# A change to a kernel

A Trainium2 kernel in Tile. Each change is traced through the code before it is run; then its result is given, and at the end why.

## The inputs

From the reference program:

~~~python
D_MODEL = 2048
BATCH = 1
SEQ = 256
DEPTH = 1
D_MIX = D_MODEL
ATTN_WIDTH = D_MIX // 2
HGRN_WIDTH = D_MIX - ATTN_WIDTH
ATTN_HEAD_DIM = 128
N_ATTN_HEADS = ATTN_WIDTH // ATTN_HEAD_DIM
HGRN_HEAD_DIM = 128
N_HGRN_HEADS = HGRN_WIDTH // HGRN_HEAD_DIM
IN_COLS = 3 * ATTN_WIDTH + 4 * HGRN_WIDTH
MOBA_BLOCK = 256
MOBA_TOPK = 3
MOBA_Q_BLOCK = 64
HGRN_CHUNK = 64
N_GROUPS = 4
EXPERTS_PER_GROUP = 4
N_EXPERTS = N_GROUPS * EXPERTS_PER_GROUP
TOPK_IN_GROUP = 2
D_EXPERT = D_MODEL // 2
RMS_EPS = 1e-6
kernel_name = "hymba_moba_hgrn2_hmoe_block"
_drawn_inputs = setup_inputs
def setup_inputs(seed: int = 0) -> dict:
    key = jax.random.key(seed)
    ks = jax.random.split(key, 16)
    f32 = jnp.float32
    def nrm(k, shape, scale):
        return jax.random.normal(k, shape, f32) * scale
    return {
        "x": nrm(ks[0], (BATCH, SEQ, D_MODEL), 1.0),
        "norm_mix_g": 1.0 + nrm(ks[1], (DEPTH, D_MODEL), 0.02),
        "w_in": nrm(ks[2], (DEPTH, D_MODEL, IN_COLS), D_MODEL ** -0.5),
        "hgrn_lb_logits": nrm(ks[3], (DEPTH + 1, HGRN_WIDTH), 0.5),
        "hgrn_out_norm_g": 1.0 + nrm(ks[4], (DEPTH, HGRN_HEAD_DIM), 0.02),
        "w_out": nrm(ks[5], (DEPTH, D_MIX, D_MODEL), D_MIX ** -0.5),
        "norm_ffn_g": 1.0 + nrm(ks[6], (DEPTH, D_MODEL), 0.02),
        "w_group_router": nrm(ks[7], (DEPTH, D_MODEL, N_GROUPS), D_MODEL ** -0.5),
        "b_group_router": nrm(ks[8], (DEPTH, N_GROUPS), 0.01),
        "w_expert_router": nrm(ks[9], (DEPTH, N_GROUPS, D_MODEL, EXPERTS_PER_GROUP), D_MODEL ** -0.5),
        "b_expert_router": nrm(ks[10], (DEPTH, N_GROUPS, EXPERTS_PER_GROUP), 0.01),
        "w_gate": nrm(ks[11], (DEPTH, N_EXPERTS, D_MODEL, D_EXPERT), D_MODEL ** -0.5),
        "w_up": nrm(ks[12], (DEPTH, N_EXPERTS, D_MODEL, D_EXPERT), D_MODEL ** -0.5),
        "w_down": nrm(ks[13], (DEPTH, N_EXPERTS, D_EXPERT, D_MODEL), D_EXPERT ** -0.5),
        "final_norm_g": 1.0 + nrm(ks[14], (D_MODEL,), 0.02),
    }
def setup_inputs(seed=0):
    import zlib
    import numpy as np
    out = dict(_drawn_inputs(seed))
    spreads = {}
    factors = {'hgrn_out_norm_g': 3.393,
     'b_group_router': 6.41,
     'b_expert_router': 21.365,
     'final_norm_g': 7.759,
     'norm_ffn_g': 4.038}
    for name, (base, spread) in spreads.items():
        noise = np.random.default_rng([zlib.crc32(name.encode()), seed]).standard_normal(out[name].shape)
        drawn = base * np.exp(spread * noise) if base else spread * noise
        out[name] = __import__('jax').numpy.asarray(drawn.astype(out[name].dtype))
    for name, factor in factors.items():
        out[name] = (out[name] * factor).astype(out[name].dtype)
    return out
~~~

## The kernel

This version passes the check below. Parts that the changes do not touch are left out, as marked.

~~~python
from collections import deque
from contextlib import ExitStack
import concourse.bass as bass
import concourse.tile as tile
from concourse import mybir
from concourse.bass import ds
from concourse._compat import with_exitstack
F32 = mybir.dt.float32
F32R = mybir.dt.float32r
BF16 = mybir.dt.bfloat16
I32 = mybir.dt.int32
U8 = mybir.dt.uint8
AF = mybir.ActivationFunctionType
ALU = mybir.AluOpType
AX = mybir.AxisListType
PSUM = bass.MemoryType.PSUM
P = 128
T = 256
NT = 2
D = 2048
NC = D // P
H = 8
DH = 128
NG = 4
NE = 16
DE = 1024
CAP = 64
EPS = 1e-6
SCALE = DH ** -0.5
FAR = 1000.0
LEVELS = (1, 2, 4, 8, 16, 32, 64)
# ... lines 32 to 39 left out
):
    nc = tc.nc
    mm = nc.tensor.matmul
    V = nc.vector
    S = nc.scalar
    cst = ctx.enter_context(tc.tile_pool(name="cst", bufs=1, side="left"))
    xpool = ctx.enter_context(tc.tile_pool(name="xpool", bufs=1, side="left"))
    cm = tc.alloc_tile_pool(name="cm", bufs=1, side="right")
    arena = ctx.enter_context(tc.tile_pool(name="arena", bufs=1, side="left"))
    pm = tc.alloc_tile_pool(name="pm", bufs=1, space=PSUM)
    def area(s, shape, dtype=F32, name="ar"):
        return arena.tile(shape, dtype, name=name, tag=f"a{s}")
    def pair(s, name):
        t = area(s, [P, 2, 1024], name=name)
        return t[:, 0], t[:, 1]
    def pbig():
        return pm.tile([P, 1024], F32, name="pp", tag="pp", bufs=2)
    def psmall():
        return pm.tile([P, 512], F32, name="pw", tag="pw", bufs=3)
    w_in_v = w_in[0].rearrange("(c p) f -> p c f", p=P)
    w_out_v = w_out[0].rearrange("(c p) f -> p c f", p=P)
    in_cols = []
    for g in range(2):
        in_cols += [1024 + 512 * g, 512 * g, 2048 + 512 * g]
    for g in range(2):
        in_cols += [4096 + 512 * g, 3072 + 512 * g, 5120 + 512 * g, 6144 + 512 * g]
    wseq = [(w_in_v, c, col) for col in in_cols for c in range(0, NC, 4)]
    wseq += [(w_out_v, 8 * hf + c, 512 * b) for hf in range(2) for b in range(4)
             for c in range(0, 8, 4)]
    raws = {}
    lastraw = None
    def issue_raw(i):
        nonlocal lastraw
        if i < len(wseq):
            src, c, col = wseq[i]
            raw = area(17 + i % 2, [P, 4, 512], name="raw")
            lastraw = nc.sync.dma_start(out=raw, in_=src[:, c:c + 4, col:col + 512]).ins
            raws[i] = raw
    X = xpool.tile([P, NT, D], F32, name="X")
    xv = x[0].rearrange("(n p) d -> p n d", p=P)
    rows = cm.tile([48, P], F32, name="rows")
    S.dma_start(out=rows[0:16], in_=norm_mix_g.rearrange("o (c p) -> (o c) p", p=P))
    S.dma_start(out=rows[16:32], in_=norm_ffn_g.rearrange("o (c p) -> (o c) p", p=P))
    S.dma_start(out=rows[32:48], in_=hgrn_lb_logits.rearrange("a (h p) -> (a h) p", p=P))
    for hf in range(2):
        for n in range(NT):
            nc.sync.dma_start(out=X[:, n, hf * 1024:(hf + 1) * 1024],
                              in_=xv[:, n, hf * 1024:(hf + 1) * 1024])
        issue_raw(hf)
    ident = cst.tile([P, P], F32, name="ident")
    nc.gpsimd.memset(ident, 1.0)
    nc.gpsimd.affine_select(out=ident, in_=ident, compare_op=ALU.is_equal, fill=0.0,
                            base=0, pattern=[[-1, P]], channel_multiplier=1)
    ones_f = cm.tile([P, 1], F32, name="ones_f")
    nc.gpsimd.memset(ones_f, 1.0)
    masks = {}
    for m in LEVELS[:5]:
        nb = 64 // m
        mf = cm.tile([P, nb, m], F32, name="mf", tag="mf", bufs=2)
# ... lines 99 to 103 left out
        mk = cm.tile([P, nb, m], U8, name=f"mask{m}")
        nc.gpsimd.tensor_copy(mk, mf)
        masks[m] = mk
    dist0 = cm.tile([P, P], F32, name="dist0")
    dist1 = cm.tile([P, T], F32, name="dist1")
# ... lines 109 to 114 left out
    slot = cst.tile([P, P], F32, name="slot")
    nc.gpsimd.iota(slot.rearrange("p (a s) -> p a s", a=2), pattern=[[0, 2], [1, CAP]],
                   base=-int(FAR), channel_multiplier=0, allow_small_or_imprecise_dtypes=True)
    before = cst.tile([P, P], BF16, name="before")
# ... lines 119 to 121 left out
    ones = cst.tile([P, P], BF16, name="ones")
    nc.gpsimd.memset(ones, 1.0)
    fold = cst.tile([P, 20], F32, name="fold")
    nc.gpsimd.memset(fold, 0.0)
    for j in range(4):
        nc.gpsimd.affine_select(out=fold, in_=fold, compare_op=ALU.not_equal, fill=1.0,
                                base=-32 * j, pattern=[[-1, 20]], channel_multiplier=1)
    rev = cst.tile([P, 4], F32, name="rev")
    nc.gpsimd.iota(rev, pattern=[[-1, 4]], base=4, channel_multiplier=0,
                   allow_small_or_imprecise_dtypes=True)
    ssq = cst.tile([P, NT, 4], F32, name="ssq")
    rin = cm.tile([P, NT], F32, name="rin")
    def rstd(dst, src, width):
        V.tensor_scalar(dst, src, 1.0 / width, EPS, ALU.mult, ALU.add)
        V.reciprocal(dst, dst)
        S.activation(dst, dst, AF.Sqrt)
    hTh = [area(0 + i, [P, 8, T], F32R, name="hTh") for i in range(2)]
    hTl = [area(2 + i, [P, 8, T], F32R, name="hTl") for i in range(2)]
    oTh = [area(4 + i, [P, 8, T], F32R, name="oTh") for i in range(2)]
    oTl = [area(6 + i, [P, 8, T], F32R, name="oTl") for i in range(2)]
    cols = cst.tile([P, 48], F32, name="cols")
    pc = psmall()
    nc.tensor.transpose(pc[:, :48], rows, ident[:48, :48])
    V.tensor_copy(cols, pc[:, :48])
    gmix = cols[:, 0:16]
    gffn = cols[:, 16:32]
    bgq = deque()
    def step(k=1):
        while k and bgq:
            try:
                next(bgq[0])
                k -= 1
            except StopIteration:
                bgq.popleft()
    def drain():
        while bgq:
            step()
    pieces = [(e, kind, i) for e in range(NE) for kind in range(3) for i in range(8)]
    slots0 = [15, 16, 10]
    slots1 = [11, 0, 1, 2, 3, 12, 13, 9, 14, 8, 4, 6, 17, 18, 5, 7, 19, 20, 21]
    NSLOT = len(slots0) + len(slots1)
    loaded = {}
    nxt = 0
    def slot_of(idx):
        n0 = len(slots0)
        return slots0[idx] if idx < n0 else slots1[(idx - n0) % len(slots1)]
    def load():
        nonlocal nxt
        e, kind, i = pieces[nxt]
        wt = area(slot_of(nxt), [P, 2048], name="wt")
        if kind < 2:
            src = (w_gate, w_up)[kind][0, e].rearrange("(c p) f -> p c f", p=P)
            nc.sync.dma_start(out=wt.rearrange("p (a b) -> p a b", a=2),
                              in_=src[:, 2 * i:2 * i + 2, :])
        elif e < NE - 1:
            nc.sync.dma_start(out=wt, in_=w_down[0, e, i * P:(i + 1) * P, :])
        else:
            b, hf = i // 2, i % 2
            nc.sync.dma_start(
                out=wt.rearrange("p (a b) -> p a b", a=4),
                in_=w_down[0, e, hf * 512:hf * 512 + 512, b * 512:(b + 1) * 512].rearrange(
                    "(c p) f -> p c f", p=P))
        loaded[nxt] = wt
        nxt += 1
    unit = 0
    ahead = {12, 20, 100, 104}
    ahead |= {112 + u for u in (1, 3, 6, 8, 11, 13, 16, 18, 21, 23, 26, 30)}
    def units():
        nonlocal unit
        i = unit // 2
        raw = raws.pop(i)
        for hf in range(2):
            t = area(19 + unit % 3, [P, 2, 2, 512], F32R, name="whl")
            S.activation(t[:, 0], raw[:, 2 * hf:2 * hf + 2], AF.Copy)
            V.tensor_tensor(t[:, 1], raw[:, 2 * hf:2 * hf + 2], t[:, 0].bitcast(F32),
                            ALU.subtract)
            if hf == 1:
                issue_raw(i + 2)
            if unit in ahead:
                with tc.issue_after(lastraw):
                    load()
            unit += 1
            yield t[:, 0], t[:, 1]
    def proj_t(hook=None):
        pp = pbig()
        for c4 in range(0, NC, 4):
            for c2, (hi, lo) in enumerate(units()):
                c = c4 + 2 * c2
                if hook:
                    hook(c)
                for k in range(2):
                    ah, al = hTh[c // 8][:, c % 8 + k], hTl[c // 8][:, c % 8 + k]
                    for j in range(4):
                        cs = slice(j * P, (j + 1) * P)
                        o = pp[:, j * T:(j + 1) * T]
                        st = c == 0 and k == 0
                        sp = c == NC - 2 and k == 1
                        mm(o, hi[:, k, cs], ah, start=st and j % 2 == 0, stop=False,
                           skip_group_check=True)
                        mm(o, hi[:, k, cs], al, start=False, stop=False, skip_group_check=True)
                        mm(o, lo[:, k, cs], ah, start=False, stop=sp, skip_group_check=True)
                step()
        return pp.rearrange("p (h t) -> p h t", h=4)
    def proj_n(aTh, aTl, c0=0, c1=NC):
        pp = pbig().rearrange("p (n f) -> p n f", n=2)
        for c4 in range(c0, c1, 4):
            for c2, (hi, lo) in enumerate(units()):
                c = c4 + 2 * c2
                for k in range(2):
                    for n in range(NT):
                        ts = slice(n * P, (n + 1) * P)
                        ah, al = aTh[c // 8][:, c % 8 + k, ts], aTl[c // 8][:, c % 8 + k, ts]
                        st = c == c0 and k == 0
                        sp = c == c1 - 2 and k == 1
                        mm(pp[:, n], ah, hi[:, k], start=st, stop=False)
                        mm(pp[:, n], ah, lo[:, k], start=False, stop=False)
                        mm(pp[:, n], al, hi[:, k], start=False, stop=sp)
                step()
        return pp
    def h_chunks(c):
        pt = psmall().rearrange("p (k t) -> p k t", k=2)
        for k in range(2):
            for n in range(NT):
                nc.tensor.transpose(pt[:, k, n * P:(n + 1) * P],
                                    X[:, n, (c + k) * P:(c + k + 1) * P], ident)
        for k in range(2):
            dh, dl = hTh[c // 8][:, c % 8 + k], hTl[c // 8][:, c % 8 + k]
            S.activation(dh, pt[:, k], AF.Copy, scale=gmix[:, c + k:c + k + 1])
            V.scalar_tensor_tensor(dl, pt[:, k], gmix[:, c + k:c + k + 1], dh.bitcast(F32),
                                   ALU.mult, ALU.subtract)
    rB = cm.tile([P, T], F32, name="rB")
    dg = cm.tile([P, NT, P], F32, name="dg")
    lb = cm.tile([P, H], F32, name="lb")
    lbc = cm.tile([P, H], F32, name="lbc")
    gno = cm.tile([P, DH], F32, name="gno")
    bias = cst.tile([P, 20], F32, name="bias")
    wr = cm.tile([P, 4, 4, 32], F32, name="wr")
    nc.gpsimd.memset(wr, 0.0)
    gfr = cm.tile([P, 4, 4], F32, name="gfr")
    def early():
        for n in range(NT):
            for hf in range(2):
                for q in range(2):
                    i = 2 * hf + q
                    jk = cst.tile([P, 512], BF16, name="jk", tag="jk", bufs=1)
                    S.activation(jk, X[:, n, i * 512:(i + 1) * 512], AF.Square,
                                 accum_out=ssq[:, n, i:i + 1])
            yield
        V.tensor_reduce(rin, ssq, AX.X, ALU.add)
        rstd(rin, rin, D)
        yield
        for n in range(NT):
            V.tensor_scalar(dg[:, n], ident, rin[:, n:n + 1], None, ALU.mult)
        pr_ = psmall()
        mm(pr_[:, :T], ones_f.to_broadcast([P, P]), dg.rearrange("p n t -> p (n t)"), start=True, stop=True)
        V.tensor_copy(rB, pr_[:, :T])
        yield
        lbm = cm.tile([P, H], F32, name="lbm")
        lbe = cm.tile([P, 2, H], F32, name="lbe")
        V.tensor_tensor(lbm, cols[:, 32:40], cols[:, 40:48], ALU.max)
        for a in range(2):
            V.tensor_tensor(lbe[:, a], cols[:, 32 + 8 * a:40 + 8 * a], lbm, ALU.subtract)
        S.activation(lbe, lbe, AF.Exp)
        V.tensor_tensor(lbm, lbe[:, 0], lbe[:, 1], ALU.add)
        V.reciprocal(lbm, lbm)
        V.tensor_tensor(lb, lbe[:, 0], lbm, ALU.mult)
        V.tensor_scalar(lbc, lb, -1.0, 1.0, ALU.mult, ALU.add)
        yield
        with tc.issue_after(lastraw):
            nc.sync.dma_start(out=gno, in_=hgrn_out_norm_g[0:1, :].to_broadcast([P, DH]))
            nc.sync.dma_start(out=bias[:, :NE], in_=b_expert_router.rearrange(
                "o g e -> o (g e)").to_broadcast([P, NE]))
            nc.sync.dma_start(out=bias[:, NE:],
                              in_=b_group_router[0:1, :].to_broadcast([P, NG]))
            nc.sync.dma_start(out=gfr, in_=norm_ffn_g[0].rearrange("(b p j) -> p b j", p=P, j=4))
        yield
        for b in range(4):
            with tc.issue_after(lastraw):
                nc.sync.dma_start(out=wr[:, b, :, NE:NE + NG],
                                  in_=w_group_router[0, b * 512:(b + 1) * 512, :].rearrange(
                                      "(p j) g -> p j g", j=4))
                for g in range(NG):
                    nc.sync.dma_start(
                        out=wr[:, b, :, 4 * g:4 * g + 4],
                        in_=w_expert_router[0, g, b * 512:(b + 1) * 512, :].rearrange(
                            "(p j) e -> p j e", j=4))
            yield
        V.tensor_tensor(wr, wr, gfr.unsqueeze(3).to_broadcast([P, 4, 4, 32]), ALU.mult)
        yield
    rBh = rB.unsqueeze(1).to_broadcast([P, 4, T])
    def hgrn(f, k, q, AT, sc, later):
        for h2 in range(2):
            pa = psmall().rearrange("p (a t) -> p a t", a=4)
            for a in range(4):
                h, n = 2 * h2 + a // 2, a % 2
                ts = slice(n * P, (n + 1) * P)
                mm(pa[:, a], k[:, h, ts], q[:, h, ts], start=True, stop=True)
            V.tensor_tensor(AT[:, 2 * h2:2 * h2 + 2].rearrange("p h n t -> p (h n) t"), pa,
                            ident.unsqueeze(1).to_broadcast([P, 4, P]), ALU.mult)
        V.tensor_tensor(q, q, f, ALU.mult)
        yield
        G = f
        go = 0
        for m in LEVELS:
# ... lines 326 to 346 left out
            if m < 64:
# ... lines 348 to 351 left out
                G = G2
# ... lines 353 to 372 left out
        os_ = cm.tile([P, NT, 4], F32, name="os", tag="os", bufs=2)
        for n in range(NT):
# ... lines 375 to 381 left out
            for h in range(4):
                jk = cm.tile([P, DH], BF16, name="jko", tag="jko", bufs=2)
# ... lines 384 to 392 left out
    def gate_out(g, sg, later):
        og = later["o"]
        V.tensor_tensor(og, og, sg.rearrange("p n (h e) -> p n h e", h=4), ALU.mult)
        yield
        for h2 in range(2):
            pt = psmall().rearrange("p (h t) -> p h t", h=2)
            for k in range(2):
                for n in range(NT):
                    nc.tensor.transpose(pt[:, k, n * P:(n + 1) * P], og[:, n, 2 * h2 + k], ident)
            cs = slice(4 * g + 2 * h2, 4 * g + 2 * h2 + 2)
            S.activation(oTh[1][:, cs], pt, AF.Copy)
            V.tensor_tensor(oTl[1][:, cs], pt, oTh[1][:, cs].bitcast(F32), ALU.subtract)
            yield
    def attention(g, qT, kT, s1, sc, later):
# ... lines 407 to 423 left out
        mx = cm.tile([P, 8], F32, name="mx", tag="mx", bufs=2)
        sm = cm.tile([P, 8], F32, name="sm", tag="sm", bufs=2)
# ... lines 426 to 463 left out
    def heads(t):
        return t.rearrange("p (h t) -> p h t", h=4)
    def tiles(t):
        return t.rearrange("p (n f) -> p n f", n=NT)
    def att_block(g, a, hook=None):
        later = {}
        kT, qT = map(heads, pair(a[0], "kq"))
        vA, s1 = pair(a[1], "vs")
        vA, s1 = tiles(vA), heads(s1)
        ps = proj_t(hook)
        V.tensor_tensor(kT, ps, rBh, ALU.mult)
        ps = proj_t()
        V.tensor_tensor(qT, ps, rBh, ALU.mult)
        bgq.append(attention(g, qT, kT, s1, area(a[2], [P, 2048], name="asc"), later))
        ps = proj_n(hTh, hTl)
        for n in range(NT):
            S.activation(vA[:, n], ps[:, n], AF.Copy, scale=rin[:, n:n + 1])
        later["vA"] = vA
    def rec_block(g, a):
        later = {}
        f, k = map(heads, pair(a[0], "fk"))
        ps = proj_t()
        V.tensor_tensor(f, ps, rBh, ALU.mult)
        S.activation(f, f, AF.Sigmoid)
        for h in range(4):
            hh = 4 * g + h
            V.tensor_scalar(f[:, h], f[:, h], lbc[:, hh:hh + 1], lb[:, hh:hh + 1],
                            ALU.mult, ALU.add)
        V.tensor_scalar(k, f, -1.0, 1.0, ALU.mult, ALU.add)
        ps = proj_t()
        q, qs = map(heads, pair(a[1], "qq"))
        V.tensor_tensor(q, ps, rBh, ALU.mult)
        S.activation(qs, q, AF.Sigmoid)
        V.tensor_tensor(q, q, qs, ALU.mult)
        AT, vv = pair(a[2], "av")
        AT = AT.rearrange("p (h n t) -> p h n t", h=4, n=NT)
        vv = tiles(vv)
        o, sg = pair(a[3], "os")
        later["o_"] = o.rearrange("p (n h e) -> p n h e", n=NT, h=4)
        bgq.append(hgrn(f, k, q, AT, area(a[4], [P, 1536], name="rsc"), later))
        ps = proj_n(hTh, hTl)
        for n in range(NT):
            S.activation(vv[:, n], ps[:, n], AF.Copy, scale=rin[:, n:n + 1])
        later["vv"] = vv
        ps = proj_n(hTh, hTl)
        sg = tiles(sg)
        for n in range(NT):
            S.activation(sg[:, n], ps[:, n], AF.Sigmoid, scale=rin[:, n:n + 1])
            V.scalar_tensor_tensor(sg[:, n], ps[:, n], rin[:, n:n + 1], sg[:, n],
                                   ALU.mult, ALU.mult)
        bgq.append(gate_out(g, sg, later))
    bgq.append(early())
    att_block(0, (8, 9, 10), h_chunks)
    att_block(1, (11, 12, 13))
    rec_block(0, (14, 8, 9, 10, 11))
    rec_block(1, (12, 13, 14, 8, 9))
    pl = pm.tile([P, T], F32, name="pl")
    x2 = X
    def out_block(b, pp, last):
        bs = slice(b * 512, (b + 1) * 512)
        for n in range(NT):
            V.tensor_tensor(x2[:, n, bs], x2[:, n, bs], pp[:, n], ALU.add)
            if last:
                jk = cst.tile([P, 512], BF16, name="jk", tag="jk", bufs=1)
                S.activation(jk, x2[:, n, bs], AF.Square, accum_out=ssq[:, n, b:b + 1])
        yield
        if not last:
            return
        for n in range(NT):
            xT = cm.tile([P, 4, P], F32, name="xT")
            pt = psmall().rearrange("p (j t) -> p j t", j=4)
            for j in range(4):
                nc.tensor.transpose(
                    pt[:, j], x2[:, n, bs].rearrange("p (q j) -> p j q", j=4)[:, j], ident)
            V.tensor_copy(xT, pt)
            yield
            for j in range(4):
                mm(pl[32 * j:32 * j + 32, n * P:(n + 1) * P], wr[:, b, j], xT[:, j],
                   start=b == 0 and n == 0, stop=b == 3, skip_group_check=True)
            yield
    for hf in range(2):
        for b in range(4):
            pp = proj_n(oTh, oTl, 8 * hf, 8 * hf + 8)
            bgq.append(out_block(b, pp, hf == 1))
    drain()
    while nxt < NSLOT:
        load()
    lt = dg.rearrange("p n t -> p (n t)")
    V.tensor_copy(lt, pl)
    plt = psmall()[:, :40].rearrange("p (n e) -> p n e", n=NT)
    for n in range(NT):
        mm(plt[:, n], lt[:, n * P:(n + 1) * P], fold, start=True, stop=True)
    r2 = cst.tile([P, NT], F32, name="r2")
    V.tensor_reduce(r2, ssq, AX.X, ALU.add)
    rstd(r2, r2, D)
    Z = cst.tile([P, 5, NT, 4], F32, name="Z")
    for n in range(NT):
        V.scalar_tensor_tensor(Z[:, :, n], plt[:, n].rearrange("p (g e) -> p g e", g=5),
                               r2[:, n:n + 1], bias.rearrange("p (g e) -> p g e", g=5),
                               ALU.mult, ALU.add)
    def first_max(dst, src, m, tmp, vm, k):
        V.tensor_reduce(m, src, AX.X, ALU.max)
        V.tensor_tensor(tmp, src, m.unsqueeze(2).to_broadcast([P, k, 4]), ALU.is_equal)
        V.tensor_tensor(tmp, tmp, rev.unsqueeze(1).to_broadcast([P, k, 4]), ALU.mult)
        V.tensor_reduce(vm, tmp, AX.X, ALU.max)
        V.tensor_tensor(dst, tmp, vm.unsqueeze(2).to_broadcast([P, k, 4]), ALU.is_equal)
    Zf = Z.rearrange("p g n e -> p (g n) e")
    ma = cst.tile([P, 10], F32, name="ma")
    mb = cst.tile([P, 8], F32, name="mb")
    vm = cst.tile([P, 10], F32, name="vm")
    tmp = cst.tile([P, 10, 4], F32, name="tmp")
    M1 = cst.tile([P, 10, 4], F32, name="M1")
    M2 = cst.tile([P, 8, 4], F32, name="M2")
    E2 = cst.tile([P, 8, 4], F32, name="E2")
# ... lines 578 to 585 left out
    selb = cst.tile([P, 4, NT, 4], BF16, name="selb")
# ... lines 587 to 593 left out
    rk = cst.tile([P, NT, 4, 4], F32, name="rk")
# ... lines 595 to 597 left out
    gs = cst.tile([P, NT], F32, name="gs")
    fac = cst.tile([P, 8], F32, name="fac")
    comb = cst.tile([P, 4, NT, 4], F32, name="comb")
    over = cst.tile([P, NT, 4, 4], F32, name="over")
    cmax = cst.tile([P, 1], F32, name="cmax")
    cmaxi = cst.tile([1, 1], I32, name="cmaxi")
    def weights_of_routes():
        V.tensor_reduce(gs, Zf[:, 8:10], AX.X, ALU.add)
        V.reciprocal(gs, gs)
        V.tensor_tensor(gs, gs, ma[:, 8:10], ALU.mult)
        V.tensor_tensor(fac, ma[:, 0:8], mb, ALU.add)
        V.reciprocal(fac, fac)
        facv = fac.rearrange("p (g n) -> p g n", g=4)
        V.tensor_tensor(facv, facv, gs.unsqueeze(1).to_broadcast([P, 4, NT]), ALU.mult)
        V.tensor_tensor(E2, Zf[:, 0:8], M2, ALU.mult)
        V.tensor_tensor(E2, E2, fac.unsqueeze(2).to_broadcast([P, 8, 4]), ALU.mult)
        V.tensor_tensor(comb, E2.rearrange("p (g n) e -> p g n e", g=4), gm, ALU.mult)
        for n in range(NT):
            V.scalar_tensor_tensor(over[:, n], pr[:, n], float(CAP), comb[:, :, n],
                                   ALU.is_ge, ALU.mult)
        V.tensor_reduce(cmax, pr[:, 2].rearrange("p g e -> p (g e)"), AX.X, ALU.max)
        V.tensor_copy(cmaxi, cmax[:1])
    weights_of_routes()
    cm.release()
    pm.release()
    mp = tc.alloc_tile_pool(name="mp", bufs=1, side="right")
    pq = tc.alloc_tile_pool(name="pq", bufs=1, space=PSUM)
    def advance():
        if nxt < len(pieces):
            load()
    def piece(e, kind, i):
        return loaded.pop((e * 3 + kind) * 8 + i)
    def pscr(tag="psc"):
        return pq.tile([P, 512], F32, name=tag, tag=tag, bufs=2)
    def gather(e):
        pg = mp.tile([P, NT, CAP], F32, name="pg")
        for n in range(NT):
            V.tensor_scalar(pg[:, n], slot[:, :CAP], rk[:, n, e:e + 1], r2[:, n:n + 1],
                            ALU.is_equal, ALU.mult)
        xn = mp.tile([P, 2, 512], F32, name="xn")
        for j in range(2):
            ps = pscr()
            for n in range(NT):
                for z in range(2):
                    b = 2 * j + z
                    mm(ps[64 * z:64 * z + 64], pg[:, n], x2[:, n, b * 512:(b + 1) * 512],
                       start=n == 0, stop=n == 1)
            S.activation(xn[:, j], ps, AF.Copy)
        xg = mp.tile([P, NC, CAP], F32, name="xg")
        for j in range(2):
            pt = pscr("pt").rearrange("p (q z s) -> p q z s", q=4, z=2)
            for q in range(4):
                nc.tensor.transpose(pt[:, q].rearrange("p z s -> p (z s)"),
                                    xn[:, j, q * P:(q + 1) * P], ident)
            for z in range(2):
                c0 = (2 * j + z) * 4
                V.tensor_tensor(xg[:, c0:c0 + 4], pt[:, :, z],
                                gffn[:, c0:c0 + 4].unsqueeze(2).to_broadcast([P, 4, CAP]),
                                ALU.mult)
        return xg
    def scatter_matrix(e):
        pcm = mp.tile([P, NT, P], F32, name="pcm")
        for n in range(NT):
            V.tensor_scalar(pcm[:, n], slot, rk[:, n, e:e + 1], comb[:, e // 4, n, e % 4:e % 4 + 1],
                            ALU.is_equal, ALU.mult)
        pt = pscr("pt").rearrange("p (n s) -> p n s", n=4)
        for n in range(NT):
            nc.tensor.transpose(pt[:, n], pcm[:, n], ident)
        pT = mp.tile([P, NT, P], F32, name="pT")
        V.tensor_copy(pT, pt[:, 0:2])
        return pT
    acc = [None, None]
    def scatter(e, pT, osb):
        for blk in range(4):
            lo = 64 * (blk % 2)
            bs = slice(blk * 512, (blk + 1) * 512)
            for n in range(NT):
                ps = pscr()
                mm(ps, pT[lo:lo + 64, n], osb[lo:lo + 64, blk // 2], start=True, stop=True)
                V.tensor_tensor(acc[n][:, bs], x2[:, n, bs] if e == 0 else acc[n][:, bs], ps,
                                ALU.add)
    def stream(ps, xg, e, kind):
        for i in range(8):
            wt = piece(e, kind, i)
            for k in range(2):
                c = 2 * i + k
                for z in range(2):
                    o = k * 1024 + z * 512
                    mm(ps[64 * z:64 * z + 64], xg[:, c], wt[:, o:o + 512],
                       start=c == 0, stop=c == NC - 1)
            advance()
    out_v = out[0].rearrange("(n p) d -> p n d", p=P)
    fs = cst.tile([P, NT, 4], F32, name="fs")
    rf = cst.tile([P, NT], F32, name="rf")
    xg = gather(0)
    pend = None
    work = None
    for e in range(NE):
        ga = pq.tile([P, 512], F32, name="ga")
        up = pq.tile([P, 512], F32, name="up")
        stream(ga, xg, e, 0)
        stream(up, xg, e, 1)
        if e == 0:
            for n in range(NT):
                acc[n] = area(slots0[n], [P, D], name=f"acc{n}")
            work = area(slots0[2], [P, 2048], name="work")
            osb = work[:, 0:1024].rearrange("p (j f) -> p j f", j=2)
            hid = work[:, 1024:1536]
            hT = work[:, 1536:2048].rearrange("p (j s) -> p j s", j=4)
        S.activation(hid, ga, AF.Silu)
        V.tensor_tensor(hid, hid, up, ALU.mult)
        if pend is not None:
            scatter(*pend)
        pT = scatter_matrix(e)
        if e + 1 < NE:
            xg = gather(e + 1)
        pt = pscr("pt").rearrange("p (j s) -> p j s", j=4)
# ... lines 715 to 717 left out
        pd = pq.tile([P, 2, 512], F32, name="pd")
        if e < NE - 1:
            for i in range(8):
                wt = piece(e, 2, i)
                z, j = i // 4, i % 4
                for blk in range(4):
                    lo = 64 * (blk % 2)
                    mm(pd[lo:lo + 64, blk // 2], hT[:, j, z * 64:z * 64 + 64],
                       wt[:, blk * 512:(blk + 1) * 512], start=i == 0, stop=i == 7)
                advance()
            S.activation(osb, pd, AF.Copy)
            pend = (e, pT, osb)
    base = (NE - 1) * 24
    sl = [slot_of(base + i) for i in (3, 0, 1)]
    gf = area(sl[0], [P, D], name="gf")
    y = [area(sl[1 + n], [P, D], name=f"y{n}") for n in range(NT)]
    nc.gpsimd.dma_start(out=gf, in_=final_norm_g.rearrange("(o d) -> o d", o=1)
                        .to_broadcast([P, D]))
    osl = osb.rearrange("p j (k f) -> p (j k) f", k=2)
    for b in range(4):
        for hf in range(2):
            wt = piece(NE - 1, 2, 2 * b + hf).rearrange("p (c f) -> p c f", c=4)
            for j in range(4):
                for z in range(2):
                    mm(pd[64 * z:64 * z + 64, b % 2, 0:256], hT[:, j, hf * 64:hf * 64 + 64],
                       wt[:, j, z * 256:(z + 1) * 256], start=hf == 0 and j == 0,
                       stop=hf == 1 and j == 3)
        S.activation(osl[:, b], pd[:, b % 2, 0:256], AF.Copy)
        bs = slice(b * 512, (b + 1) * 512)
# ... lines 747 to 755 left out
        for n in range(NT):
            jk = cst.tile([P, 512], BF16, name="jk", tag="jk", bufs=1)
# ... lines 758 to 762 left out
    for hf in range(2):
# ... lines 764 to 766 left out
        for n in range(NT):
            nc.sync.dma_start(out=out_v[:, n, hs], in_=y[n][:, hs])
    pq.release()
    mp.release()
    overv = over.rearrange("p n g e -> p n (g e)")
    nover = nc.values_load(cmaxi[:1, :1], min_val=0, max_val=T)
    with tc.If(nover > CAP):
        with tc.tile_pool(name="ovp", bufs=1, space=PSUM) as ovp:
            free = [s for s in range(NSLOT) if s not in slots0 + sl]
            h2T = [area(free.pop(), [P, 8, T], name="h2T") for _ in range(2)]
            oc = cst.tile([P, NT], F32, name="oc")
            for n in range(NT):
                xs = area(free.pop(), [P, D], name="xs")
                V.tensor_scalar(xs, x2[:, n], r2[:, n:n + 1], None, ALU.mult)
                for c in range(NC):
                    pt = ovp.tile([P, P], F32, name="pt", tag="pt", bufs=2)
                    nc.tensor.transpose(pt, xs[:, c * P:(c + 1) * P], ident)
                    V.tensor_scalar(h2T[c // 8][:, c % 8, n * P:(n + 1) * P], pt,
                                    gffn[:, c:c + 1], None, ALU.mult)
# ... lines 786 to 789 left out
            with tc.For_i(0, NE, 1) as e:
                wi = 0
                def rows4(src, c, c0):
                    nonlocal wi
                    wt = wts[wi % 4]
                    wi += 1
                    nc.sync.dma_start(out=wt, in_=src[0, ds(e, 1), c * P:(c + 4) * P,
                                                      c0:c0 + 512].rearrange(
                        "o (c p) f -> p (o c) f", p=P))
                    return wt
                V.tensor_copy(oc, overv[:, :, ds(e, 1)].rearrange("p n o -> p (n o)"))
                for fb in range(2):
                    for kind, src in ((0, w_gate), (1, w_up)):
                        ps = ovp.tile([P, NT, 512], F32, name="ps", tag="ps", bufs=2)
# ... lines 804 to 813 left out
                    for j in range(4):
                        for n in range(NT):
                            pt = ovp.tile([P, P], F32, name="pt", tag="pt", bufs=2)
                            nc.tensor.transpose(pt, hd[:, n, j * P:(j + 1) * P], ident)
                            V.tensor_copy(hTo[:, 4 * fb + j, n * P:(n + 1) * P], pt)
                for b in range(4):
                    ps = ovp.tile([P, NT, 512], F32, name="ps", tag="ps", bufs=2)
# ... lines 821 to 835 left out
_INS = ['x', 'norm_mix_g', 'w_in', 'hgrn_lb_logits', 'hgrn_out_norm_g', 'w_out', 'norm_ffn_g',
        'w_group_router', 'b_group_router', 'w_expert_router', 'b_expert_router',
        'w_gate', 'w_up', 'w_down', 'final_norm_g']
_OUTS = [((1, 256, 2048), 'float32')]
def kernel(**inputs):
# ... lines 841 to 847 left out
    for name in _INS:
        a = _np.ascontiguousarray(inputs[name])
        arrays[f"in_{name}_dram"] = a
        args.append(nc.dram_tensor(f"in_{name}_dram", a.shape, _mybir.dt.from_np(a.dtype),
                                   kind="ExternalInput").ap())
    for i, (shape, dtype) in enumerate(_OUTS):
        dt = _mybir.dt.from_np(_np.dtype(dtype))
        args.append(nc.dram_tensor(f"out_{i}_dram", shape, dt, kind="ExternalOutput").ap())
# ... lines 856 to 861 left out
~~~

## The check

Each version is built for the chip and then run in the instruction-level simulator with its race detector on. The run must end, and the outputs must be finite and agree with the reference within bounds. A version can fail by a data race, a semaphore race, a deadlock, NaN or inf, wrong values, a read of memory that it has not written, or a refusal by the build. The simulator fills memory that was never written with NaN and refuses most reads of bytes that still belong to an earlier tile. Tile gives a tile its slot at its first write; tiles of one tag take their slots in the order in which the code first writes them, while other ready work may be reordered; a deadlock over slots is found when the kernel is built.

## Change 1, to the kernel above

~~~diff
--- before.py
+++ after.py
@@ -63,29 +63,41 @@
         in_cols += [1024 + 512 * g, 512 * g, 2048 + 512 * g]
     for g in range(2):
         in_cols += [4096 + 512 * g, 3072 + 512 * g, 5120 + 512 * g, 6144 + 512 * g]
-    wseq = [(w_in_v, c, col) for col in in_cols for c in range(0, NC, 4)]
-    wseq += [(w_out_v, 8 * hf + c, 512 * b) for hf in range(2) for b in range(4)
-             for c in range(0, 8, 4)]
+    wseq = [(w_in_v, c, 4, col) for col in in_cols for c in range(0, NC, 4)]
+    half0 = [(512 * b, 512) for b in range(4)]
+    half1 = half0[:3] + [(1536, 256), (1792, 256)]
+    for c0, blocks in ((0, half0), (8, half1)):
+        wseq += [(w_out_v, c0 + c, 2048 // w, col) for col, w in blocks
+                 for c in range(0, 8, 2048 // w)]
     raws = {}
     lastraw = None
     def issue_raw(i):
         nonlocal lastraw
         if i < len(wseq):
-            src, c, col = wseq[i]
-            raw = area(17 + i % 2, [P, 4, 512], name="raw")
-            lastraw = nc.sync.dma_start(out=raw, in_=src[:, c:c + 4, col:col + 512]).ins
+            src, c, k, col = wseq[i]
+            w = 2048 // k
+            raw = area(17 + i % 2, [P, k, w], name="raw")
+            for h in ((0, k // 2), (k // 2, k)) if i == 0 else ((0, k),):
+                lastraw = nc.sync.dma_start(
+                    out=raw[:, h[0]:h[1]], in_=src[:, c + h[0]:c + h[1], col:col + w]).ins
             raws[i] = raw
     X = xpool.tile([P, NT, D], F32, name="X")
     xv = x[0].rearrange("(n p) d -> p n d", p=P)
-    rows = cm.tile([48, P], F32, name="rows")
-    S.dma_start(out=rows[0:16], in_=norm_mix_g.rearrange("o (c p) -> (o c) p", p=P))
-    S.dma_start(out=rows[16:32], in_=norm_ffn_g.rearrange("o (c p) -> (o c) p", p=P))
-    S.dma_start(out=rows[32:48], in_=hgrn_lb_logits.rearrange("a (h p) -> (a h) p", p=P))
-    for hf in range(2):
-        for n in range(NT):
-            nc.sync.dma_start(out=X[:, n, hf * 1024:(hf + 1) * 1024],
-                              in_=xv[:, n, hf * 1024:(hf + 1) * 1024])
-        issue_raw(hf)
+    grow = cm.tile([16, P], F32, name="grow")
+    S.dma_start(out=grow, in_=norm_mix_g.rearrange("o (c p) -> (o c) p", p=P))
+    rows = cm.tile([32, P], F32, name="rows")
+    frow = cst.tile([16, P], F32, name="frow")
+    def load_x(q):
+        nc.sync.dma_start(out=X[:, :, q * 512:(q + 1) * 512], in_=xv[:, :, q * 512:(q + 1) * 512])
+    load_x(0)
+    issue_raw(0)
+    load_x(1)
+    issue_raw(1)
+    load_x(2)
+    load_x(3)
+    S.dma_start(out=rows[0:16], in_=norm_ffn_g.rearrange("o (c p) -> (o c) p", p=P))
+    S.dma_start(out=rows[16:32], in_=hgrn_lb_logits.rearrange("a (h p) -> (a h) p", p=P))
+    S.dma_start(out=frow, in_=final_norm_g.rearrange("(c p) -> c p", p=P))
     ident = cst.tile([P, P], F32, name="ident")
     nc.gpsimd.memset(ident, 1.0)
     nc.gpsimd.affine_select(out=ident, in_=ident, compare_op=ALU.is_equal, fill=0.0,
@@ -129,7 +141,9 @@
     rev = cst.tile([P, 4], F32, name="rev")
     nc.gpsimd.iota(rev, pattern=[[-1, 4]], base=4, channel_multiplier=0,
                    allow_small_or_imprecise_dtypes=True)
-    ssq = cst.tile([P, NT, 4], F32, name="ssq")
+    ssq = cst.tile([P, NT, 5], F32, name="ssq")
+    rf = cst.tile([P, NT], F32, name="rf")
+    nc.gpsimd.memset(rf, 1.0)
     rin = cm.tile([P, NT], F32, name="rin")
     def rstd(dst, src, width):
         V.tensor_scalar(dst, src, 1.0 / width, EPS, ALU.mult, ALU.add)
@@ -140,11 +154,13 @@
     oTh = [area(4 + i, [P, 8, T], F32R, name="oTh") for i in range(2)]
     oTl = [area(6 + i, [P, 8, T], F32R, name="oTl") for i in range(2)]
     cols = cst.tile([P, 48], F32, name="cols")
-    pc = psmall()
-    nc.tensor.transpose(pc[:, :48], rows, ident[:48, :48])
-    V.tensor_copy(cols, pc[:, :48])
     gmix = cols[:, 0:16]
     gffn = cols[:, 16:32]
+    def columns(dst, src, k):
+        pc = psmall()
+        nc.tensor.transpose(pc[:, :k], src, ident[:k, :k])
+        V.tensor_copy(dst, pc[:, :k])
+    columns(gmix, grow, 16)
     bgq = deque()
     def step(k=1):
         while k and bgq:
@@ -157,14 +173,14 @@
         while bgq:
             step()
     pieces = [(e, kind, i) for e in range(NE) for kind in range(3) for i in range(8)]
-    slots0 = [15, 16, 10]
-    slots1 = [11, 0, 1, 2, 3, 12, 13, 9, 14, 8, 4, 6, 17, 18, 5, 7, 19, 20, 21]
-    NSLOT = len(slots0) + len(slots1)
+    first = [15, 16, 10, 11, 0, 1, 2, 3, 12, 13, 9, 14, 8, 4, 6, 17, 18, 5, 7, 19, 20, 21]
+    NSLOT = len(first)
+    alias = first[13:16]
+    cycle = [s for s in first if s not in alias]
     loaded = {}
     nxt = 0
     def slot_of(idx):
-        n0 = len(slots0)
-        return slots0[idx] if idx < n0 else slots1[(idx - n0) % len(slots1)]
+        return first[idx] if idx < NSLOT else cycle[(idx - NSLOT) % len(cycle)]
     def load():
         nonlocal nxt
         e, kind, i = pieces[nxt]
@@ -177,10 +193,13 @@
             nc.sync.dma_start(out=wt, in_=w_down[0, e, i * P:(i + 1) * P, :])
         else:
             b, hf = i // 2, i % 2
-            nc.sync.dma_start(
-                out=wt.rearrange("p (a b) -> p a b", a=4),
-                in_=w_down[0, e, hf * 512:hf * 512 + 512, b * 512:(b + 1) * 512].rearrange(
-                    "(c p) f -> p c f", p=P))
+            k = 4 if b < 3 else 2
+            for a in range(0, 4, k):
+                r0 = (hf * 4 + a) * P
+                nc.sync.dma_start(
+                    out=wt.rearrange("p (a b) -> p a b", a=4)[:, a:a + k],
+                    in_=w_down[0, e, r0:r0 + k * P, b * 512:(b + 1) * 512].rearrange(
+                        "(c p) f -> p c f", p=P))
         loaded[nxt] = wt
         nxt += 1
     unit = 0
@@ -190,10 +209,11 @@
         nonlocal unit
         i = unit // 2
         raw = raws.pop(i)
+        k = raw.shape[1] // 2
         for hf in range(2):
-            t = area(19 + unit % 3, [P, 2, 2, 512], F32R, name="whl")
-            S.activation(t[:, 0], raw[:, 2 * hf:2 * hf + 2], AF.Copy)
-            V.tensor_tensor(t[:, 1], raw[:, 2 * hf:2 * hf + 2], t[:, 0].bitcast(F32),
+            t = area(19 + unit % 3, [P, 2, k, 1024 // k], F32R, name="whl")
+            S.activation(t[:, 0], raw[:, k * hf:k * hf + k], AF.Copy)
+            V.tensor_tensor(t[:, 1], raw[:, k * hf:k * hf + k], t[:, 0].bitcast(F32),
                             ALU.subtract)
             if hf == 1:
                 issue_raw(i + 2)
@@ -222,22 +242,22 @@
                         mm(o, lo[:, k, cs], ah, start=False, stop=sp, skip_group_check=True)
                 step()
         return pp.rearrange("p (h t) -> p h t", h=4)
-    def proj_n(aTh, aTl, c0=0, c1=NC):
-        pp = pbig().rearrange("p (n f) -> p n f", n=2)
-        for c4 in range(c0, c1, 4):
-            for c2, (hi, lo) in enumerate(units()):
-                c = c4 + 2 * c2
-                for k in range(2):
+    def proj_n(aTh, aTl, c0=0, c1=NC, w=512):
+        pp = pbig().rearrange("p (n f) -> p n f", n=2)[:, :, 0:w]
+        c = c0
+        while c < c1:
+            for hi, lo in units():
+                for k in range(1024 // w):
                     for n in range(NT):
                         ts = slice(n * P, (n + 1) * P)
-                        ah, al = aTh[c // 8][:, c % 8 + k, ts], aTl[c // 8][:, c % 8 + k, ts]
-                        st = c == c0 and k == 0
-                        sp = c == c1 - 2 and k == 1
-                        mm(pp[:, n], ah, hi[:, k], start=st, stop=False)
+                        ah, al = aTh[c // 8][:, c % 8, ts], aTl[c // 8][:, c % 8, ts]
+                        mm(pp[:, n], ah, hi[:, k], start=c == c0, stop=False)
                         mm(pp[:, n], ah, lo[:, k], start=False, stop=False)
-                        mm(pp[:, n], al, hi[:, k], start=False, stop=sp)
+                        mm(pp[:, n], al, hi[:, k], start=False, stop=c == c1 - 1)
+                    c += 1
                 step()
         return pp
+    h_last = [None]
     def h_chunks(c):
         pt = psmall().rearrange("p (k t) -> p k t", k=2)
         for k in range(2):
@@ -246,7 +266,7 @@
                                     X[:, n, (c + k) * P:(c + k + 1) * P], ident)
         for k in range(2):
             dh, dl = hTh[c // 8][:, c % 8 + k], hTl[c // 8][:, c % 8 + k]
-            S.activation(dh, pt[:, k], AF.Copy, scale=gmix[:, c + k:c + k + 1])
+            h_last[0] = S.activation(dh, pt[:, k], AF.Copy, scale=gmix[:, c + k:c + k + 1]).ins
             V.scalar_tensor_tensor(dl, pt[:, k], gmix[:, c + k:c + k + 1], dh.bitcast(F32),
                                    ALU.mult, ALU.subtract)
     rB = cm.tile([P, T], F32, name="rB")
@@ -255,19 +275,17 @@
     lbc = cm.tile([P, H], F32, name="lbc")
     gno = cm.tile([P, DH], F32, name="gno")
     bias = cst.tile([P, 20], F32, name="bias")
-    wr = cm.tile([P, 4, 4, 32], F32, name="wr")
+    wr = cm.tile([P, NC, 32], F32, name="wr")
     nc.gpsimd.memset(wr, 0.0)
-    gfr = cm.tile([P, 4, 4], F32, name="gfr")
+    gfr = cm.tile([P, NC], F32, name="gfr")
     def early():
-        for n in range(NT):
-            for hf in range(2):
-                for q in range(2):
-                    i = 2 * hf + q
+        for i in range(4):
+            for n in range(NT):
+                with tc.issue_after(h_last[0]):
                     jk = cst.tile([P, 512], BF16, name="jk", tag="jk", bufs=1)
                     S.activation(jk, X[:, n, i * 512:(i + 1) * 512], AF.Square,
                                  accum_out=ssq[:, n, i:i + 1])
-            yield
-        V.tensor_reduce(rin, ssq, AX.X, ALU.add)
+        V.tensor_reduce(rin, ssq[:, :, 0:4], AX.X, ALU.add)
         rstd(rin, rin, D)
         yield
         for n in range(NT):
@@ -276,6 +294,7 @@
         mm(pr_[:, :T], ones_f.to_broadcast([P, P]), dg.rearrange("p n t -> p (n t)"), start=True, stop=True)
         V.tensor_copy(rB, pr_[:, :T])
         yield
+        columns(cols[:, 16:48], rows, 32)
         lbm = cm.tile([P, H], F32, name="lbm")
         lbe = cm.tile([P, 2, H], F32, name="lbe")
         V.tensor_tensor(lbm, cols[:, 32:40], cols[:, 40:48], ALU.max)
@@ -293,20 +312,22 @@
                 "o g e -> o (g e)").to_broadcast([P, NE]))
             nc.sync.dma_start(out=bias[:, NE:],
                               in_=b_group_router[0:1, :].to_broadcast([P, NG]))
-            nc.sync.dma_start(out=gfr, in_=norm_ffn_g[0].rearrange("(b p j) -> p b j", p=P, j=4))
-        yield
-        for b in range(4):
+        yield
+        for col, w in half1:
+            j, c = w // P, col // P
             with tc.issue_after(lastraw):
-                nc.sync.dma_start(out=wr[:, b, :, NE:NE + NG],
-                                  in_=w_group_router[0, b * 512:(b + 1) * 512, :].rearrange(
-                                      "(p j) g -> p j g", j=4))
+                nc.sync.dma_start(out=gfr[:, c:c + j], in_=norm_ffn_g[0, col:col + w].rearrange(
+                    "(p j) -> p j", j=j))
+                nc.sync.dma_start(out=wr[:, c:c + j, NE:NE + NG],
+                                  in_=w_group_router[0, col:col + w, :].rearrange(
+                                      "(p j) g -> p j g", j=j))
                 for g in range(NG):
                     nc.sync.dma_start(
-                        out=wr[:, b, :, 4 * g:4 * g + 4],
-                        in_=w_expert_router[0, g, b * 512:(b + 1) * 512, :].rearrange(
-                            "(p j) e -> p j e", j=4))
-            yield
-        V.tensor_tensor(wr, wr, gfr.unsqueeze(3).to_broadcast([P, 4, 4, 32]), ALU.mult)
+                        out=wr[:, c:c + j, 4 * g:4 * g + 4],
+                        in_=w_expert_router[0, g, col:col + w, :].rearrange(
+                            "(p j) e -> p j e", j=j))
+            yield
+        V.tensor_tensor(wr, wr, gfr.unsqueeze(2).to_broadcast([P, NC, 32]), ALU.mult)
         yield
     rBh = rB.unsqueeze(1).to_broadcast([P, 4, T])
     def hgrn(f, k, q, AT, sc, later):
@@ -471,6 +492,9 @@
         vA, s1 = pair(a[1], "vs")
         vA, s1 = tiles(vA), heads(s1)
         ps = proj_t(hook)
+        if hook:
+            bgq.append(early())
+            step(2)
         V.tensor_tensor(kT, ps, rBh, ALU.mult)
         ps = proj_t()
         V.tensor_tensor(qT, ps, rBh, ALU.mult)
@@ -512,39 +536,42 @@
             V.scalar_tensor_tensor(sg[:, n], ps[:, n], rin[:, n:n + 1], sg[:, n],
                                    ALU.mult, ALU.mult)
         bgq.append(gate_out(g, sg, later))
-    bgq.append(early())
     att_block(0, (8, 9, 10), h_chunks)
     att_block(1, (11, 12, 13))
     rec_block(0, (14, 8, 9, 10, 11))
     rec_block(1, (12, 13, 14, 8, 9))
     pl = pm.tile([P, T], F32, name="pl")
     x2 = X
-    def out_block(b, pp, last):
-        bs = slice(b * 512, (b + 1) * 512)
+    def out_block(b, col, w, pp, last):
+        bs = slice(col, col + w)
         for n in range(NT):
             V.tensor_tensor(x2[:, n, bs], x2[:, n, bs], pp[:, n], ALU.add)
             if last:
                 jk = cst.tile([P, 512], BF16, name="jk", tag="jk", bufs=1)
-                S.activation(jk, x2[:, n, bs], AF.Square, accum_out=ssq[:, n, b:b + 1])
+                S.activation(jk[:, 0:w], x2[:, n, bs], AF.Square, accum_out=ssq[:, n, b:b + 1])
         yield
         if not last:
             return
+        k = w // P
         for n in range(NT):
             xT = cm.tile([P, 4, P], F32, name="xT")
             pt = psmall().rearrange("p (j t) -> p j t", j=4)
-            for j in range(4):
+            for j in range(k):
                 nc.tensor.transpose(
-                    pt[:, j], x2[:, n, bs].rearrange("p (q j) -> p j q", j=4)[:, j], ident)
-            V.tensor_copy(xT, pt)
-            yield
-            for j in range(4):
-                mm(pl[32 * j:32 * j + 32, n * P:(n + 1) * P], wr[:, b, j], xT[:, j],
-                   start=b == 0 and n == 0, stop=b == 3, skip_group_check=True)
-            yield
-    for hf in range(2):
-        for b in range(4):
-            pp = proj_n(oTh, oTl, 8 * hf, 8 * hf + 8)
-            bgq.append(out_block(b, pp, hf == 1))
+                    pt[:, j], x2[:, n, bs].rearrange("p (q j) -> p j q", j=k)[:, j], ident)
+            V.tensor_copy(xT[:, 0:k], pt[:, 0:k])
+            yield
+            for j in range(k):
+                mm(pl[32 * j:32 * j + 32, n * P:(n + 1) * P], wr[:, col // P + j], xT[:, j],
+                   start=b == 0 and n == 0, stop=b == (4 if j < 2 else 2),
+                   skip_group_check=True)
+            yield
+    for hf, blocks in ((0, half0), (1, half1)):
+        for b, (col, w) in enumerate(blocks):
+            pp = proj_n(oTh, oTl, 8 * hf, 8 * hf + 8, w)
+            bgq.append(out_block(b, col, w, pp, hf == 1))
+        if hf == 0:
+            S.activation(rf[:, 0:1], rf[:, 0:1], AF.Sqrt)
     drain()
     while nxt < NSLOT:
         load()
@@ -617,7 +644,6 @@
                                    ALU.is_ge, ALU.mult)
         V.tensor_reduce(cmax, pr[:, 2].rearrange("p g e -> p (g e)"), AX.X, ALU.max)
         V.tensor_copy(cmaxi, cmax[:1])
-    weights_of_routes()
     cm.release()
     pm.release()
     mp = tc.alloc_tile_pool(name="mp", bufs=1, side="right")
@@ -688,8 +714,8 @@
             advance()
     out_v = out[0].rearrange("(n p) d -> p n d", p=P)
     fs = cst.tile([P, NT, 4], F32, name="fs")
-    rf = cst.tile([P, NT], F32, name="rf")
     xg = gather(0)
+    weights_of_routes()
     pend = None
     work = None
     for e in range(NE):
@@ -699,8 +725,8 @@
         stream(up, xg, e, 1)
         if e == 0:
             for n in range(NT):
-                acc[n] = area(slots0[n], [P, D], name=f"acc{n}")
-            work = area(slots0[2], [P, 2048], name="work")
+                acc[n] = area(alias[n], [P, D], name=f"acc{n}")
+            work = area(alias[2], [P, 2048], name="work")
             osb = work[:, 0:1024].rearrange("p (j f) -> p j f", j=2)
             hid = work[:, 1024:1536]
             hT = work[:, 1536:2048].rearrange("p (j s) -> p j s", j=4)
@@ -731,8 +757,13 @@
     sl = [slot_of(base + i) for i in (3, 0, 1)]
     gf = area(sl[0], [P, D], name="gf")
     y = [area(sl[1 + n], [P, D], name=f"y{n}") for n in range(NT)]
-    nc.gpsimd.dma_start(out=gf, in_=final_norm_g.rearrange("(o d) -> o d", o=1)
-                        .to_broadcast([P, D]))
+    S.activation(rf[:, 0:1], rf[:, 0:1], AF.Sqrt)
+    for q in range(4):
+        ps = pscr("pt").rearrange("p (c f) -> p c f", c=4)
+        for c in range(4):
+            mm(ps[:, c], ident[0:16, 4 * q + c:4 * q + c + 1].to_broadcast([16, P]), frow,
+               start=True, stop=True)
+        S.activation(gf[:, q * 512:(q + 1) * 512], ps.rearrange("p c f -> p (c f)"), AF.Copy)
     osl = osb.rearrange("p j (k f) -> p (j k) f", k=2)
     for b in range(4):
         for hf in range(2):
@@ -772,7 +803,7 @@
     nover = nc.values_load(cmaxi[:1, :1], min_val=0, max_val=T)
     with tc.If(nover > CAP):
         with tc.tile_pool(name="ovp", bufs=1, space=PSUM) as ovp:
-            free = [s for s in range(NSLOT) if s not in slots0 + sl]
+            free = [s for s in range(NSLOT) if s not in alias + sl]
             h2T = [area(free.pop(), [P, 8, T], name="h2T") for _ in range(2)]
             oc = cst.tile([P, NT], F32, name="oc")
             for n in range(NT):
~~~

### Trace

1. Hunks in order.
   - `wseq` entries gain a chunk count; the second output half gets blocks of width 512, 512, 512, 256, 256. `issue_raw` shapes raw tiles `[P, k, w]` (tags a17/a18).
   - `rows` splits into `grow` and `rows[0:32]`, and `frow` is new; X loads come in quarters.
   - `ssq` gets 5 columns; `rf` is created early and set to 1.0; `columns` fills `cols` in two parts.
   - Slots become `first`, `alias`, `cycle`; the last down loads are split.
   - `units`, `proj_n`, `early`, `wr`, `gfr` and `out_block` are reshaped; `early` starts after the first projection.
   - `weights_of_routes()` moves behind both releases and `gather(0)`.
   - `acc` and `work` use `alias`; `gf` is formed by matmul; `free` excludes `alias`.

2. Are the weight streams consumed exactly? The input part has 14*4 = 56 raws. Half 0 has 4*2 = 8. Half 1 has 3*2 + 2*1 = 8. The total stays 72 raws, 144 units. For width 256, `raw` is `[P, 8, 256]`, `k` is 4, and `t` is `[P, 2, 4, 256]`, 8192 bytes as before. `proj_n` starts at c = 8, takes four chunks per unit and ends at 16. At width 512 it takes two per unit. `start=c == c0` and `stop=c == c1 - 1` hit the first and last chunk. Each n has its own 2 KiB bank.

3. Raw 0 is loaded in two halves, [0:2] and [2:4]. Both write the same tile, and each unit reads one half. All bytes are written.

4. Who writes `cols`? `columns(gmix, grow, 16)` writes 0:16 before `h_chunks`. `rows[0:16]` holds the FFN gain and `rows[16:32]` the logits, so the later transpose gives 16:32 and 32:48. `lbm` reads 32:48 after that. `gffn` is first read in `gather`.

5. Does `rB` exist before `V.tensor_tensor(kT, ps, rBh, ALU.mult)`? `step(2)` runs the first yield (`ssq`, `rin`) and the second (`rB`). `early` has 3 + 1 + 5 + 1 = 10 yields. Two run at once and eight during units 8..15, so it is through before attention is appended at unit 16. `h_last[0]` is set by the hook by then.

6. Router: column starts 0, 512, 1024, 1536, 1792 give `wr` chunks 0, 4, 8, 12, 14. Both the load `(p j)` and the transpose `(q j)` use the same j, 4 or 2. On `pl`, `start` falls on b = 0, n = 0 in each of four quadrants; the Trainium skill's PSUM page says clearing is per bank and quadrant, so n = 1 then overwrites and later blocks add. Stops are b = 4 for j < 2 and b = 2 otherwise. All five `ssq` columns are written before `r2`; `rin` reduces only 0:4.

7. `pp` has two slots. Half 1 blocks start at units 128, 132, 136, 140, 142. With an empty queue, block 0 takes steps 132..136, block 1 takes 137..141, and block 2's add is coded after the matmuls of unit 142, which want its slot. Is that a cycle? The add needs only block 2's finished matmuls, and VectorE's earlier subtract for unit 142 needs the release by unit 139. PE waits, VectorE does not: no cycle.

8. Slots: `first` equals the old concatenation, so the 22 initial loads are unchanged. `alias` is [4, 6, 17], pieces 13, 14, 15. Piece 22 takes slot 15 (piece 0), piece 34 slot 8 (piece 12), piece 35 slot 18 (piece 16), piece 41 slot 15 again. Alias slots are not reused by pieces. `acc` and `work` follow pieces 13..15, all consumed by both streams of e = 0.

9. `gf`: base is 360. Piece 363 has cycle index 341 % 19 = 18, slot 21; piece 382 has 360 % 19 = 18, the same slot. So the first write of `gf` waits until piece 382 is read at b = 3, coded later. The four `pt` tiles have two slots, so q = 2 also waits. Does b = 0..3 need them? The printed matmuls use `pd`, and the ACT copy uses `osl`; neither needs `gf` or `pt`. Those ready instructions can be scheduled ahead. The lines 747 to 755 are left out; a `pt` tile there that the b = 3 matmuls need would close a cycle, but none is printed.

10. Values of `gf`: `ident[0:16, 4q+c]` broadcast against `frow` selects row 4q+c on all 128 partitions. The 16 products cover 2048 columns. K = 16 at partition 0 is legal, and `frow` is loaded at the start. `rf` is 1.0 before both Sqrt calls, so they are finite.

11. `weights_of_routes()` reads `pr`, whose definition is left out. `pm` takes 2*2 + 3 + 1 = 8 banks, so if `pr` is in PSUM it is a `pm` tile, read after `pm.release()` and after `gather(0)` has written `pq` tiles. Is the order held? Releases are made per tile and depend on all its accessors, so a `pq` tile in that bank would wait for these VectorE reads. The reads depend on `Z`, `ma`, `M2` and `pr`, none of them produced by `gather(0)`, so that wait is not circular. Whether an access recorded after the pool's release counts is not printed; this remains the open risk.

12. Space: arena 22*8192 = 180224 and X 16384 give 196608, leaving about 16,200 of about 212,800. Printed `cst` tiles, padded to 32 bytes, sum to about 5152 and `cm` to about 11040, together 16192. Growth is 512 + 512 + 32. The margin is only a few tens of bytes before hidden tiles, so a total cannot be formed.

13. Overflow branch: 22 - 6 = 16 free tags, excluding `acc`, `work`, `gf` and `y`. `comb`, `over` and `cmaxi` are written before e = 0 scatters and before the load of `nover`.

14. Weighing: indices, counts and accumulation flags close. The riskiest new access is the late read of `pr`, closed by the release depending on all accessors; next are the SBUF margin and the late slot of `gf`. No printed line establishes a fault, so the forecast is a pass with moderate confidence.

Verdict before the run: it passes the check (chance of passing: 66 in 100).

### Result

The version passed the check.

## Why change 1 passed

A near version read memory that it had not written, or went out of bounds:

~~~text
RuntimeError: Attempt to read data for sbuf tensor rB_171 (id: 43) accessed memory that's uninitialized
~~~

From that version to this one:

~~~diff
--- before.py
+++ after.py
@@ -280,6 +280,4 @@
     gfr = cm.tile([P, NC], F32, name="gfr")
     def early():
-        for i in range(7):
-            yield
         for i in range(4):
             for n in range(NT):
@@ -495,4 +493,7 @@
         vA, s1 = tiles(vA), heads(s1)
         ps = proj_t(hook)
+        if hook:
+            bgq.append(early())
+            step(2)
         V.tensor_tensor(kT, ps, rBh, ALU.mult)
         ps = proj_t()
@@ -536,5 +537,4 @@
                                    ALU.mult, ALU.mult)
         bgq.append(gate_out(g, sg, later))
-    bgq.append(early())
     att_block(0, (8, 9, 10), h_chunks)
     att_block(1, (11, 12, 13))
~~~

The easiest break was `V.tensor_tensor(kT, ps, rBh, ALU.mult)`, the first read of `rB`. Its only printed write, `V.tensor_copy(rB, pr_[:, :T])`, sits inside the generator `early()`, so it is traced only when a step reaches it.

The first `proj_t(hook)` makes eight `step()` calls, one per unit. In the near version `early()` was queued before the block and began with `for i in range(7): yield`. Calls 1 to 7 took those yields, and call 8 ran the squares, `rin` and `rstd`. The copy into `rB` belonged to call 9, in the next `proj_t`, after the `kT` multiply was already in the code. The message names `rB_171` as uninitialized, which fits exactly.

The deciding rule comes from the code and Tile's tracing: dependencies follow the order of traced accesses, so a write coded later cannot feed an earlier read.

This version appends `early()` after the projection and calls `step(2)`. The first advance makes `rin`, the second writes `rB`, both before the multiply. The kernel before the change was safe by count: two yields for the squares, one for `rin`, and `rB` written by the fourth of eight steps.

On a chip the near version would likewise read `rB` before any write; not run.

The trace in hindsight. Step 5 decided it: it asked whether `rB` exists before the `kT` multiply and closed it with `step(2)`. Its recount holds: ten yields, two at once and eight in units 8 to 15.



Steps 9, 11 and 12 rested partly on left-out lines. The pass settles for the build and the simulator that the late `gf` slot makes no deadlock, that reading `pr` after `pm.release()` does no harm, and that SBUF space suffices. Step 14 calls the `pr` read closed by the release rule, though step 11 had left it open; the result supports the closing but does not show the mechanism.

To carry over. When a change moves or delays a generator that emits instructions between matmuls, count its yields against the `step()` calls coded before the first read of each tile it writes.
